# A change to a kernel

A Trainium2 kernel in Tile. Each change is traced through the code before it is run; then its result is given, and at the end why.

## The inputs

From the reference program:

~~~python
D_MODEL = 1024
BATCH = 1
SEQ = 256
DEPTH = 1
D_RNN = D_MODEL
RNN_BLOCKS = 8
RNN_BLOCK_W = D_RNN // RNN_BLOCKS
CONV_RNN = 4
RG_LRU_C = 8.0
DIFF_HEADS = 4
DIFF_HEAD_DIM = 64
DIFF_QK = DIFF_HEADS * 2 * DIFF_HEAD_DIM
DIFF_WIDTH = DIFF_HEADS * 2 * DIFF_HEAD_DIM
FOX_HEADS = 8
FOX_HEAD_DIM = 64
FOX_WIDTH = FOX_HEADS * FOX_HEAD_DIM
N_BUCKETS = 32
MAX_EXACT = N_BUCKETS // 2
MAX_DISTANCE = 128
Q_BLOCK = 128
D_FF = ((8 * D_MODEL // 3 + 127) // 128) * 128
CONV_FFN = 3
N_BRANCH = 3
EPS = 1e-6
IN_WIDTHS = (D_RNN, D_RNN, DIFF_QK, DIFF_QK, DIFF_WIDTH, FOX_WIDTH, FOX_WIDTH, FOX_WIDTH, FOX_HEADS, N_BRANCH * D_MODEL)
N_IN = int(sum(IN_WIDTHS))
IN_SPLITS = tuple(int(v) for v in np.cumsum(IN_WIDTHS)[:-1])
DEPTH_2 = 2
HEAD_DIM = 64
DIL_PATTERNS = ((128, 1), (512, 4), (2048, 16))
DIL_HEADS = 4
N_DIL_SUB = DIL_HEADS * len(DIL_PATTERNS)
DIL_QKV = N_DIL_SUB * HEAD_DIM
DIL_OUT = DIL_HEADS * HEAD_DIM
DIL_BLOCK = 64
WIN_HALF = 128
WIN_BLOCK = 128
def setup_inputs(seed=0):
    out = dict(first_inputs(seed))
    for name, value in second_inputs(seed + 1).items():
        if name != "x":
            out[name + "_2"] = value
    return out
def setup_inputs(seed=0):
    import zlib
    import numpy as np
    out = dict(_drawn_inputs(seed))
    spreads = {}
    factors = {'rg_b_r': 8.0,
     'rg_b_i': 8.0,
     'diff_lq1': 6.818,
     'diff_subln_g': 3.142,
     'gate_b': 5.478,
     'norm_mix_2': 2.96,
     'b_gate_2': 2.991,
     'sink_logit_2': 22.264,
     'norm_final_2': 7.691}
    for name, (base, spread) in spreads.items():
        noise = np.random.default_rng([zlib.crc32(name.encode()), seed]).standard_normal(out[name].shape)
        drawn = base * np.exp(spread * noise) if base else spread * noise
        out[name] = __import__('jax').numpy.asarray(drawn.astype(out[name].dtype))
    for name, factor in factors.items():
        out[name] = (out[name] * factor).astype(out[name].dtype)
    return out
~~~

## The kernel

This version passes the check below. Parts that the changes do not touch are left out, as marked.

~~~python
import math
from contextlib import ExitStack
import numpy as np
import concourse.bass as bass
import concourse.tile as tile
from concourse import mybir
from concourse._compat import with_exitstack
F32 = mybir.dt.float32
F32R = mybir.dt.float32r
AF = mybir.ActivationFunctionType
ALU = mybir.AluOpType
AX = mybir.AxisListType
PSUM = bass.MemoryType.PSUM
DRAM = bass.MemoryType.DRAM
P = 128
T = 256
D = 1024
KT = D // P
CH = 2048
NEG = -1.0e30
EPS = 1e-6
DFF_T = 22
def _places(widths):
    at, places = 0, {}
    for n, w in widths:
        places[n] = (at, w)
        at += w
    return places, at
PV, NPV = _places([("final_g", 8), ("norm_mix", 16), ("b_gate", 32), ("norm_ffn", 16), ("router", 512)])
P1, NP1 = _places([
    ("norm1_g", 8), ("conv_w", 32), ("conv_b", 8), ("b_r", 8), ("b_i", 8), ("rg_a", 8), ("subln", 1),
    ("gate_b", 24), ("norm2_g", 8), ("fconv_w", 132), ("fconv_b", 44), ("fox_b", 1), ("rel", 4), ("w_f", 64),
    ("cmask", 128), ("onehot", 384),
])
CV, NCV = _places([("ident", 128), ("ones_d", 1), ("ones_h", 1), ("slot", 32), ("sum4", 16)])
WIN_SLOPES = [2.0 ** (-8.0 * i / 16) for i in range(1, 17)]
DIL_SLOPES = [2.0 ** (-8.0 * i / 12) for i in range(1, 13)]
WIN_PAIRS = [(i, 4 + i) for i in range(4)] + [(8 + i, 12 + i) for i in range(4)]
R1, R2A, R2B, NSPLIT = 4, 5, 6, 3
ENDS = ((0, 512), (512, 256), (768, 256))
STOP = None
class _Stop(Exception):
    pass
class _Pool:
    def __init__(self, tc, **k):
        self.tc, self.k = tc, k
    def __enter__(self):
        self.p = self.tc.alloc_tile_pool(**self.k)
        return self.p
    def __exit__(self, *e):
        self.p.release()
@with_exitstack
def tile_net(ctx: ExitStack, tc: tile.TileContext, a, out, dbg=None):
    nc = tc.nc
    dbg = dbg or {}
    def dump(name, src):
        if name in dbg:
            nc.sync.dma_start(dbg[name], src)
        if STOP == name:
            raise _Stop
    cp = ctx.enter_context(_Pool(tc, name="const", bufs=1))
    hp = ctx.enter_context(_Pool(tc, name="act", bufs=1))
    qp = ctx.enter_context(_Pool(tc, name="work", bufs=1))
    sp = ctx.enter_context(_Pool(tc, name="split", bufs=NSPLIT))
    ring = ctx.enter_context(_Pool(tc, name="ring", bufs=R1, side="right"))
    x = hp.tile([P, KT, T], F32, name="x", tag="x")
    pv = cp.tile([P, NPV], F32, name="pv")
    cv = cp.tile([P, NCV], F32, name="cv")
    bc = cp.tile([P, 320], F32, name="bc")
    first = ring.tile([P, CH], F32, name="w", tag="w")
    p1 = None
    def start(pool):
        nonlocal p1
        p1 = pool.tile([P, NP1], F32, name="p1", tag="p1")
        vecs = P1["cmask"][0]
# ... lines 76 to 84 left out
    def vec(name, i=0, q0=0, q1=P):
        if name in PV:
            return pv[q0:q1, PV[name][0] + i : PV[name][0] + i + 1]
        return p1[q0:q1, P1[name][0] + i : P1[name][0] + i + 1]
    def con(name):
        at, w = CV[name]
        return cv[:, at : at + w]
    def one(name, q1=P):
        at, w = P1[name]
        return p1[:q1, at : at + w]
    ident = con("ident")
    eps = cp.tile([P, 1], F32, name="eps")
    nc.vector.memset(eps, EPS)
    def pairs(ps):
        return ps.rearrange("p (n t) -> p n t", n=2)
    turn = [0]
    def load(src):
        w = ring.tile([P, CH], F32, name="w", tag="w")
        nc.sync.dma_start(w, src)
        return w
    def split_w(sp, w, hf):
        s = slice(hf * 1024, hf * 1024 + 1024)
        wh = sp.tile([P, 1024], F32R, name="wh", tag="wh")
        wl = sp.tile([P, 1024], F32R, name="wl", tag="wl")
        nc.scalar.copy(wh, w[:, s])
        turn[0] += 1
        eng = nc.gpsimd if turn[0] % 2 == 0 else nc.vector
        eng.tensor_tensor(wl, w[:, s], wh.bitcast(F32), op=ALU.subtract)
        return wh, wl
    def mm3(ps, wh, wl, xh, xl, first, last):
        nc.tensor.matmul(ps, wh, xh, start=first, stop=False)
        nc.tensor.matmul(ps, wh, xl, start=False, stop=False)
        nc.tensor.matmul(ps, wl, xh, start=False, stop=last)
    def dense_tile(ps, wh, wl, h):
        for k in range(KT):
            b = slice(k * P, k * P + P)
            mm3(ps, wh[:, b], wl[:, b], h[0][:, k, :], h[1][:, k, :], k == 0, k == KT - 1)
    def dense_pair(ps, w, sp, h, begun=None):
        for n in range(2):
            wh, wl = begun if begun and n == 0 else split_w(sp, w, n)
            dense_tile(ps[:, n, :], wh, wl, h)
    def dense_tok(psA, psB, w, sp, h):
        hh, hl = h
        for hf in range(2):
            wh, wl = split_w(sp, w, hf)
            for t, ps in ((0, psA), (1, psB)):
                tk = slice(t * P, t * P + P)
                for kk in range(4):
                    k = hf * 4 + kk
                    b = slice(kk * 256, kk * 256 + 256)
                    mm3(ps, hh[:, k, tk], hl[:, k, tk], wh[:, b], wl[:, b], k == 0, k == KT - 1)
    def split_act(hi, lo, src):
        nc.scalar.copy(hi, src)
        nc.vector.tensor_tensor(lo, src, hi.bitcast(F32), op=ALU.subtract)
    def act_pair():
        return tuple(hp.tile([P, KT, T], F32R, name=f"H{c}", tag=f"H{c}") for c in "ab")
    def new_acc(name="acc"):
        return cp.tile([P, T], F32, name=name, tag=name, bufs=1)
    def square_in(acc, src, first, scale=1.0):
        if first:
            nc.scalar.activation(acc, src, AF.Square, scale=scale)
            return
        sq = cp.tile([P, T], F32, name="sq", tag="sq", bufs=2)
        nc.scalar.activation(sq, src, AF.Square, scale=scale)
        nc.vector.tensor_tensor(acc, acc, sq, op=ALU.add)
    def feed(h, k, gain):
        nc.scalar.activation(h[0][:, k, :], x[:, k, :], AF.Copy, scale=gain)
        nc.vector.scalar_tensor_tensor(
            h[1][:, k, :], x[:, k, :], gain, h[0][:, k, :].bitcast(F32), op0=ALU.mult, op1=ALU.subtract
        )
    def mean_tok(ps, o, acc):
        for t in range(2):
            nc.tensor.matmul(
                ps[:, o + t : o + t + 1], acc[:, t * P : t * P + P], con("ones_d"), start=True, stop=True
            )
    def over_sqrt(name, ms):
        r = cp.tile([P, 2], F32, name=name, tag=name, bufs=1)
        nc.scalar.activation(r, ms, AF.Sqrt, bias=eps)
        nc.vector.reciprocal(r, r)
        return r
    def rms_tok(acc, ps, name="rtok"):
        mean_tok(ps, 0, acc)
        return over_sqrt(name, ps[:, 0:2])
    def spread(ps, r, n=2):
        for t in range(n):
            nc.tensor.matmul(
                ps[:, t * P : t * P + P], r[:, t : t + 1].to_broadcast([P, P]), ident, start=True, stop=True
            )
    def rms_all(r, ps, name="rms"):
        spread(ps, r)
        R = cp.tile([P, T], F32, name=name, tag=name, bufs=1)
        nc.scalar.copy(R, ps[:, :T])
        return R
    def over_rms(dst, ps, R, n=2):
        nc.vector.tensor_tensor(dst, ps, R.unsqueeze(1).to_broadcast([P, n, T]), op=ALU.mult)
    def log1p_exp_neg_abs(tp, y, w, np_):
        def t(nm):
            return tp.tile([np_, w], F32, name=nm, tag=f"{nm}{w}", bufs=1)
# ... lines 183 to 195 left out
        return acc
    def gelu2(dst, u):
        nc.scalar.activation(dst, u, AF.Square, scale=math.sqrt(0.044715))
        nc.vector.scalar_tensor_tensor(dst, dst, 1.0, u, op0=ALU.add, op1=ALU.mult)
        nc.scalar.activation(dst, dst, AF.Tanh, scale=math.sqrt(2.0 / math.pi))
        nc.vector.scalar_tensor_tensor(dst, dst, 1.0, u, op0=ALU.add, op1=ALU.mult)
    def conv(dst, u, wname, bname, taps, stride, i):
        nc.scalar.activation(
            dst, u, AF.Identity, bias=vec(bname, i), scale=vec(wname, (taps - 1) * stride + i)
        )
        for s in range(1, taps):
            nc.vector.scalar_tensor_tensor(
                dst[:, s:], u[:, : T - s], vec(wname, (taps - 1 - s) * stride + i), dst[:, s:],
                op0=ALU.mult, op1=ALU.add,
            )
    def to_T(blocks, pp, dst):
        n = len(blocks)
        ps = pp.tile([P, 512], F32, name="ps_t", tag="t")
        for i, b in enumerate(blocks):
            nc.tensor.transpose(ps[:, i * P : i * P + P], b, ident)
        nc.scalar.copy(dst, ps[:, : n * P])
    def merge(M, i, tg, parts, tp, tags=("m0", "m1")):
        m0 = tp.tile([P, T], F32, name="m0", tag=tags[0], bufs=2)
        for b, ps in enumerate(parts):
            if b == 0:
                nc.vector.scalar_tensor_tensor(m0, tg[b], 1.0, ps, op0=ALU.add, op1=ALU.mult)
            else:
                m1 = tp.tile([P, T], F32, name="m1", tag=tags[1], bufs=2)
# ... lines 224 to 229 left out
    def first_block():
        with ExitStack() as es:
            def pool(name, bufs=1, **k):
                return es.enter_context(_Pool(tc, name=name, bufs=bufs, **k))
# ... lines 234 to 238 left out
            def psd():
                return pp.tile([P, 512], F32, name="ps_d", tag="d", bufs=3)
            def pss():
                return pp.tile([P, 512], F32, name="ps_s", tag="s", bufs=2)
            def psv():
                return pp.tile([P, 512], F32, name="ps_v", tag="v", bufs=1)
# ... lines 245 to 249 left out
            Y = yp.tile([P, 2, 16, T], F32R, name="Y", tag="Y")
            hb = rp.tile([P, 40], F32, name="hb", tag="hb")
# ... lines 252 to 254 left out
            Q = qp.tile([P, 6, 4, T], F32, name="Q", tag="Q")
# ... lines 256 to 258 left out
            nck = rp.tile([8, T], F32, name="nck", tag="nck")
            rms = rtok = None
            def decay():
# ... lines 262 to 266 left out
                with _Pool(tc, name="b1n", bufs=1) as tp:
                    wf = tp.tile([P, 2, 64], F32R, name="wf", tag="wf", bufs=1)
# ... lines 269 to 273 left out
                    fl = tp.tile([8, T], F32, name="fl", tag="fl", bufs=1)
# ... lines 275 to 279 left out
                    one8 = tp.tile([8, T], F32, name="one8", tag="one8", bufs=1)
                    nc.vector.memset(one8, 1.0)
                    nc.vector.tensor_tensor_scan(nck, one8, fl, 0.0, op0=ALU.mult, op1=ALU.add)
            def qk(dst, c0, mid=None):
                for i in range(2):
                    ps = pairs(psd())
                    if c0 + i == 0:
                        dense_pair(ps, first, sp, h, begun)
                    else:
                        dense_pair(ps, load(a["w_qk"][c0 + i]), sp, h)
                    if mid is not None and i == 0:
                        mid()
                    over_rms(dst[:, 2 * i : 2 * i + 2, :], ps, rms)
            def vv(dst, c0):
                for i in range(2):
                    psA, psB = psd(), psd()
                    dense_tok(psA[:, :T], psB[:, :T], load(a["w_v"][c0 + i]), sp, h)
                    for t, ps in ((0, psA), (1, psB)):
                        nc.scalar.activation(
                            dst[:, t, i * T : i * T + T], ps[:, :T], AF.Copy, scale=rtok[:, t : t + 1]
                        )
            qk(fq, 0, decay)
            with _Pool(tc, name="b1t", bufs=2, side="right", reuse_waits="tile") as tp:
                SEG = ((0, slice(0, 256)), (1, slice(256, 384)))
                def scores(qs, ks, kt):
                    pq = [pss(), pss()]
                    for qr, kr, o in ((slice(128, 256), slice(0, 256), 0), (slice(0, 128), slice(0, 128), 256)):
                        for c in range(2):
                            b = slice(64 * c, 64 * c + 64)
                            nc.tensor.matmul(
                                pq[c][:, o : o + kr.stop], qs[b, kt, qr], ks[b, kt, kr], start=True, stop=True
                            )
                    return pq
                def soft(z):
                    mx = tp.tile([P, 2, 2], F32, name="mx", tag="mx")
                    sm = tp.tile([P, 2, 2], F32, name="sm", tag="sm")
                    for t, s in SEG:
                        nc.vector.tensor_reduce(mx[:, t, :], z[:, :, s], axis=AX.X, op=ALU.max, negate=True)
                    for t, s in SEG:
                        for c in range(2):
                            nc.scalar.activation(
                                z[:, c, s], z[:, c, s], AF.Exp, bias=mx[:, t, c : c + 1], accum_out=sm[:, t, c : c + 1]
                            )
                    nc.vector.reciprocal(sm, sm)
                    return sm
                def blocks(zc):
                    return [zc[:, 256:384], zc[:, 0:128], zc[:, 128:256]]
                qk(fk, 2)
                vv(fv, 0)
                for j in range(4):
                    z = tp.tile([P, 2, 384], F32, name="z", tag="z")
                    pq = scores(fq, fk, j)
                    for c in range(2):
# ... lines 333 to 337 left out
                        cm = tp.tile([P, 384], F32, name="cm", tag="cm")
# ... lines 339 to 346 left out
                    for c in range(2):
                        for t, s in SEG:
                            nc.vector.tensor_scalar(z[:, c, s], z[:, c, s], rs[:, t, c : c + 1], None, op0=ALU.mult)
                        pt = tp.tile([P, 384], F32, name="pt", tag="pt")
# ... lines 351 to 361 left out
                lam = tp.tile([P, 4], F32, name="lam", tag="lam", bufs=1)
                lt = tp.tile([P, 64], F32, name="lt", tag="lt", bufs=1)
# ... lines 364 to 373 left out
                sg = tp.tile([P, 1], F32, name="sg", tag="sg", bufs=1)
                nc.vector.tensor_scalar(sg, vec("subln"), 1.0 - lam_init, None, op0=ALU.mult)
                scr = dp.tile([4, P, 384], F32, name="scr", tag="scr")
                for hd in range(4):
# ... lines 378 to 382 left out
                    rr = tp.tile([P, 384], F32, name="rr", tag="cm")
                    nc.vector.tensor_copy(rr, psr[:, :384])
                    nc.scalar.dma_start(scr[hd], rr)
                bias = tp.tile([P, 4, 384], F32, name="bias", tag="bias", bufs=1)
# ... lines 387 to 393 left out
                od = tp.tile([P, 4, T], F32, name="od", tag="od", bufs=1)
                orr = tp.tile([P, 8], F32, name="orr", tag="orr", bufs=1)
# ... lines 396 to 398 left out
                for hd in range(4):
                    z = tp.tile([P, 2, 384], F32, name="z", tag="z")
# ... lines 401 to 412 left out
                    pt = tp.tile([P, 384], F32, name="pt", tag="pt")
# ... lines 414 to 418 left out
                    sq = tp.tile([P, T], F32, name="osq", tag="osq", bufs=1)
# ... lines 420 to 436 left out
            with _Pool(tc, name="b1g", bufs=2, side="right", reuse_waits="tile") as gp:
                ca = rp.tile([P, 8], F32, name="ca", tag="ca", bufs=1)
                na = rp.tile([P, 8], F32, name="na", tag="na", bufs=1)
# ... lines 440 to 444 left out
                def rnn_tile(b):
                    q = b % 4
                    if q == 0:
                        for nm in ("ix", "ea", "vv", "gl"):
                            st[nm] = rp.tile([P, 4, T], F32, name=nm, tag=nm)
# ... lines 450 to 452 left out
                    u = rp.tile([P, 2, T], F32, name="u", tag="u", bufs=2)
                    over_rms(u, ps, rms)
                    gelu2(gl[:, q, :], u[:, 1, :])
                    xc = rp.tile([P, T], F32, name="xc", tag="xc", bufs=2)
                    conv(xc, u[:, 0, :], "conv_w", "conv_b", 4, 8, b)
                    rgw = rp.tile([P, 2, P], F32, name="rgw", tag="rgw", bufs=2)
# ... lines 459 to 471 left out
                    for i in range(0, 4, 2):
                        e2 = rp.tile([P, 2, T], F32, name="e2", tag="u", bufs=2)
# ... lines 474 to 485 left out
                def gate_tile(j):
                    i, jj = j % 3, j // 3
                    if i == 0:
                        tgs[jj] = gp.tile([P, 3, 2, T], F32, name="tg", tag=f"tg{jj}", bufs=1)
                    ps = pairs(psd())
                    dense_pair(ps, load(a["w_gate"][j]), sp, h)
                    tg = tgs[jj][:, i]
                    over_rms(tg, ps, rms)
                    for n in range(2):
                        c = 16 + 8 * i + 2 * jj + n
                        nc.scalar.activation(tg[:, n, :], tg[:, n, :], AF.Tanh, bias=hb[:, c : c + 1], scale=0.5)
# ... lines 497 to 499 left out
                M = qp.tile([P, 2, KT, T], F32R, name="M", tag="Q")
                for i in range(8):
                    w = load(a["w_br"][i])
                    pA, pB = psd(), psd()
                    outs = [pA[:, 0:T]] * 8 + [pA[:, T:]] * 4 + [pB[:, 0:T]] * 4
                    for hf in range(2):
                        wh, wl = split_w(sp, w, hf)
                        for kk in range(8):
                            k = hf * 8 + kk
                            bs = slice(kk * P, kk * P + P)
                            mm3(outs[k], wh[:, bs], wl[:, bs], Y[:, 0, k, :], Y[:, 1, k, :],
                                k in (0, 8, 12), k in (7, 11, 15))
# ... lines 512 to 514 left out
                for j in range(4):
                    add_out(a["w_out1"][j], j, sp, M, psd)
                    for k in (2 * j, 2 * j + 1):
                        square_in(acc, x[:, k, :], k == 0)
                        feed(h, k, vec("norm2_g", k))
                dump("x_mix", x)
            with _Pool(tc, name="b1f", bufs=2) as tp:
                Ah = yp.tile([P, DFF_T, T], F32R, name="Ah", tag="Y")
                Al = qp.tile([P, DFF_T, T], F32R, name="Al", tag="Q")
                for j in range(DFF_T):
                    ps = pairs(psd())
                    dense_pair(ps, load(a["w_up"][j]), sp, h)
                    if j == 0:
                        rms = rms_all(rms_tok(acc, psv()), psv())
                    up = tp.tile([P, 2, T], F32, name="up", tag="up")
                    over_rms(up, ps, rms)
                    u = tp.tile([P, 2, T], F32, name="u2", tag="u2")
                    for n in range(2):
                        conv(u[:, n, :], up[:, n, :], "fconv_w", "fconv_b", 3, 44, j + DFF_T * n)
                    gg = tp.tile([P, T], F32, name="fg", tag="fg")
# ... lines 535 to 539 left out
                gain = tp.tile([P, 8], F32, name="gain", tag="gain", bufs=1)
# ... lines 541 to 544 left out
                for c in range(11):
                    w = load(a["w_down1"][c])
                    for hf in range(2):
                        wh, wl = split_w(sp, w, hf)
                        for kk in range(8):
                            n, k = divmod(blk, DFF_T)
                            if k == 0:
                                ps = psd()
                            bs = slice(kk * P, kk * P + P)
                            mm3(ps[:, :T], wh[:, bs], wl[:, bs], Ah[:, k, :], Al[:, k, :], k == 0, k == DFF_T - 1)
                            if k == DFF_T - 1:
                                xo = tp.tile([P, T], F32, name="xo", tag="xo")
                                nc.vector.tensor_tensor(xo, ps[:, :T], x[:, n, :], op=ALU.add)
                                nc.scalar.copy(
                                    x[:, n, :].rearrange("p (r i) -> p r i", r=4), xo.rearrange(perm, r=4)
                                )
# ... lines 561 to 564 left out
        def stats(psv):
            ps = psv()
            mean_tok(ps, 0, acc)
            mean_tok(ps, 2, acc2)
            t1 = over_sqrt("rtok", ps[:, 0:2])
            ms = cp.tile([P, 2], F32, name="ms", tag="ms")
            nc.vector.tensor_tensor(ms, t1, ps[:, 2:4], op=ALU.mult)
            nc.vector.tensor_tensor(ms, ms, t1, op=ALU.mult)
            t2 = over_sqrt("rtok2", ms)
            nc.vector.tensor_tensor(t2, t2, t1, op=ALU.mult)
            r2 = rms_all(t2, psv(), "rms2")
            r1 = rms_all(t1, psv())
            def scale_x():
                for k in range(KT):
                    nc.vector.scalar_tensor_tensor(
                        x[:, k, :], x[:, k, :], vec("final_g", k), r1, op0=ALU.mult, op1=ALU.mult
                    )
                dump("x_b1", x)
            return r2, t2, scale_x
        return h, stats
    def add_out(src, j, sp, M, psd):
        w = load(src)
        for n in range(2):
            ps = psd()
            wh, wl = split_w(sp, w, n)
            dense_tile(ps[:, :T], wh, wl, (M[:, 0], M[:, 1]))
            nc.vector.tensor_tensor(x[:, 2 * j + n, :], ps[:, :T], x[:, 2 * j + n, :], op=ALU.add)
    def mixer(l, h, stats, w0=None):
        with ExitStack() as es:
            def pool(name, bufs=1, **k):
                return es.enter_context(_Pool(tc, name=f"m{l}{name}", bufs=bufs, reuse_waits="tile", **k))
            pp = pool("p", 2, space=PSUM)
            gates = es.enter_context(ExitStack())
            yp = gates.enter_context(_Pool(tc, name=f"m{l}y", bufs=1, reuse_waits="tile"))
            gp = gates.enter_context(_Pool(tc, name=f"m{l}g", bufs=1, reuse_waits="tile"))
            def psd():
                return pp.tile([P, 512], F32, name="ps_d", tag="d", bufs=3)
            def pss():
                return pp.tile([P, 512], F32, name="ps_s", tag="s", bufs=2)
            def psv():
                return pp.tile([P, 512], F32, name="ps_v", tag="v", bufs=1)
            att = es.enter_context(ExitStack())
            tp = att.enter_context(_Pool(tc, name=f"m{l}t", bufs=2, side="right", reuse_waits="tile"))
            far = tp.tile([P, 3, 512], F32, name="far", tag="far", bufs=1)
            hb = gp.tile([P, 16], F32, name="hb", tag="hb", bufs=1)
            at = PV["b_gate"][0] + 16 * l
            nc.vector.tensor_scalar(hb, pv[:, at : at + 16], 0.5, None, op0=ALU.mult)
            Y = yp.tile([P, 2, 10, T], F32R, name="Y", tag="Y")
            Q = qp.tile([P, 28, T], F32, name="Q", tag="Q")
            kw = tp.tile([P, 2, T], F32, name="kw", tag="kw", bufs=1)
            qw, vw = Q[:, 0:8], Q[:, 8:10]
            qa, ka = Q[:, 10:16], Q[:, 16:22]
            va = Q[:, 22:28].rearrange("p a t -> p (a t)").rearrange("p (t c) -> p t c", t=2)
            w1 = a["w_in2"]
            rms = rtok = after = None
            def qk(dst, c0, n, mid=False):
                nonlocal rms, rtok, after
                for i in range(n):
                    ps = pairs(psd())
                    dense_pair(ps, w0 if mid and w0 else load(w1[l, c0 + i]), sp, h)
                    if mid:
                        rms, rtok, after = stats(psv)
                    over_rms(dst[:, 2 * i : 2 * i + 2, :], ps, rms)
            def vv(dst, c0, n):
                for i in range(n):
                    psA, psB = psd(), psd()
                    dense_tok(psA[:, :T], psB[:, :T], load(w1[l, c0 + i]), sp, h)
                    for t, ps in ((0, psA), (1, psB)):
                        nc.scalar.activation(
                            dst[:, t, i * T : i * T + T], ps[:, :T], AF.Copy, scale=rtok[:, t : t + 1]
                        )
            qk(kw, 0, 1, True)
            vv(vw, 1, 1)
            nc.gpsimd.tensor_copy(far[:, 0, 0:1], rms[:, 0:1])
            nc.sync.dma_start(far, a["far"].rearrange("p (g k) -> p g k", g=3))
            if after:
                after()
            qk(qw, 2, 4)
            for j, pair in enumerate(WIN_PAIRS):
                z = tp.tile([P, 2, 512], F32, name="zw", tag="zw")
                kt = j // 4
                pq = [pss(), pss()]
                for t in range(2):
                    for c in range(2):
                        b = slice(64 * c, 64 * c + 64)
                        nc.tensor.matmul(
                            pq[c][:, t * T : t * T + T], qw[b, j, t * P : t * P + P], kw[b, kt, :],
                            start=True, stop=True,
                        )
                for c in range(2):
                    nc.vector.scalar_tensor_tensor(
                        z[:, c, :], far[:, 0], -8.0 * WIN_SLOPES[pair[c]], pq[c], op0=ALU.mult, op1=ALU.add
                    )
                mx = tp.tile([P, 4], F32, name="mx", tag="mx")
                sm = tp.tile([P, 4], F32, name="sm", tag="sm")
                es_ = tp.tile([P, 4], F32, name="es", tag="es")
                sk = bc[:, 256 + 32 * l + 4 * j : 256 + 32 * l + 4 * j + 4]
                zf = z.rearrange("p c (t k) -> p (c t) k", t=2)
                nc.vector.tensor_reduce(mx, zf, axis=AX.X, op=ALU.max)
                nc.vector.scalar_tensor_tensor(mx, mx, 0.125, sk, op0=ALU.mult, op1=ALU.max)
                nc.vector.tensor_tensor(es_, sk, mx, op=ALU.subtract)
                nc.vector.tensor_scalar(mx, mx, -1.0, None, op0=ALU.mult)
                nc.scalar.activation(es_, es_, AF.Exp)
# ... lines 668 to 672 left out
                nc.vector.reciprocal(sm, sm)
                po = psv()
                pts = []
                for c in range(2):
# ... lines 677 to 679 left out
                    pt = tp.tile([P, 512], F32, name="pt", tag="pt", bufs=3)
                    to_T([zf[:, 2 * c + t, k * P : k * P + P] for k in range(2) for t in range(2)], pp, pt)
                    pts.append(pt)
                for k in range(2):
                    for c in range(2):
                        kvh = pair[c] // 4
                        nc.tensor.matmul(
                            po[64 * c : 64 * c + 64, :T], vw[:, k, kvh * 64 : kvh * 64 + 64],
                            pts[c][:, k * T : k * T + T], start=k == 0, stop=k == 1,
                        )
                split_act(Y[:, 0, 2 + j], Y[:, 1, 2 + j], po[:, :T])
            dump(f"ob{l}", Y[:, :, 2:10].bitcast(F32))
            qk(qa, 6, 3)
            qk(ka, 9, 3)
            vv(va, 12, 3)
            for j in range(2):
                pts = []
                for c in range(2):
                    s = 2 * j + c
                    b = slice(64 * c, 64 * c + 64)
                    pt = tp.tile([P, 2, 4, P], F32, name="pd", tag="pd")
                    pts.append(pt)
                    for t in range(2):
                        tk = slice(t * P, t * P + P)
                        z = tp.tile([P, 512], F32, name="zd", tag="zd")
                        ps = pss()
                        parts = ((s, slice(0, T), slice(0, T)), (4 + s, slice(256, 384), tk), (8 + s, slice(384, 512), tk))
                        for n, o, kr in parts:
                            nc.tensor.matmul(ps[:, o], qa[b, n // 2, tk], ka[b, n // 2, kr], start=True, stop=True)
                        for n, o, kr in parts:
                            nc.vector.scalar_tensor_tensor(
                                z[:, o], far[:, 1 + t, o], -8.0 * DIL_SLOPES[n], ps[:, o], op0=ALU.mult, op1=ALU.add
                            )
                        mx = tp.tile([P, 1], F32, name="md", tag="md")
                        sm = tp.tile([P, 1], F32, name="sd", tag="sd")
# ... lines 715 to 719 left out
                        to_T([z[:, i * P : i * P + P] for i in range(4)], pp, pt[:, t].rearrange("p i q -> p (i q)"))
                po = psv()
                for c in range(2):
                    s = 2 * j + c
                    o = po[64 * c : 64 * c + 64, :]
                    for k in range(2):
                        nc.tensor.matmul(
                            o[:, :T], va[:, k, s * 64 : s * 64 + 64], pts[c][:, :, k, :], start=k == 0, stop=False
                        )
                    for i in range(2):
                        n = 4 + 4 * i + s
                        for t in range(2):
                            nc.tensor.matmul(
                                o[:, t * P : t * P + P], va[:, t, n * 64 : n * 64 + 64], pts[c][:, t, 2 + i, :],
                                start=False, stop=i + t == 2,
                            )
                split_act(Y[:, 0, j], Y[:, 1, j], po[:, :T])
            dump(f"oa{l}", Y[:, :, 0:2].bitcast(F32))
            att.close()
            r2a = late.enter_context(_Pool(tc, name=f"e{l}a", bufs=2 * R2A, side="right", reuse_waits="tile"))
            xl = Experts(l, r2a)
            xl.prefetch(R2A + 4)
            tg = gp.tile([P, 2, KT, T], F32, name="tg", tag="tg", bufs=1)
            for j in range(4):
                for i in range(2):
                    ps = pairs(psd())
                    dense_pair(ps, load(w1[l, 15 + 2 * j + i]), sp, h)
                    over_rms(tg[:, i, 2 * j : 2 * j + 2, :], ps, rms)
                    for k in (2 * j, 2 * j + 1):
                        nc.scalar.activation(
                            tg[:, i, k, :], tg[:, i, k, :], AF.Tanh, bias=hb[:, 8 * i + k : 8 * i + k + 1], scale=0.5
                        )
            M = qp.tile([P, 2, KT, T], F32R, name="M", tag="Q")
            blk = 0
            for i in range(8):
                ps = psd()
                for k in range(10):
                    if blk % 16 == 0:
                        w = load(a["w_br2"][l, blk // 16])
                    if blk % 8 == 0:
                        wh, wl = split_w(sp, w, blk // 8 % 2)
                    bs = slice((blk % 8) * P, (blk % 8) * P + P)
                    mm3(ps[:, 0:T] if k < 2 else ps[:, T:], wh[:, bs], wl[:, bs],
                        Y[:, 0, k, :], Y[:, 1, k, :], k in (0, 2), k in (1, 9))
                    blk += 1
                merge(M, i, [tg[:, 0, i, :], tg[:, 1, i, :]], [ps[:, 0:T], ps[:, T:]], gp)
            gates.close()
            xl.r2b = late.enter_context(_Pool(tc, name=f"e{l}b", bufs=R2B, reuse_waits="tile"))
            xl.prefetch(R2B)
            acc = new_acc()
            xg = hp.tile([P, KT, T], F32, name="xg", tag="Ha")
            at = PV["router"][0] + 256 * l
            pl = pss()
            for j in range(4):
                add_out(a["w_out2"][l, j], j, sp, M, psd)
                for k in (2 * j, 2 * j + 1):
                    nc.vector.tensor_scalar(xg[:, k, :], x[:, k, :], vec("norm_ffn", 8 * l + k), None, op0=ALU.mult)
                    square_in(acc, x[:, k, :], k == 0)
                if j == 2:
                    nc.scalar.activation(cp.tile([P, 1], F32, name="far1", tag="far1"), acc[:, 0:1], AF.Sqrt)
# ... lines 780 to 787 left out
            lp = cp.tile([P, T], F32, name="lp", tag="sq", bufs=2)
            nc.scalar.copy(lp, pl[:, :T])
            rt = rms_tok(acc, psv())
            pls = pss()
            for t in range(2):
                nc.tensor.matmul(
                    pls[:, 16 * t : 16 * t + 16], lp[:, t * P : t * P + P], con("sum4"), start=True, stop=True
                )
            lg = cp.tile([P, 2, 16], F32, name="lg", tag="lg")
            for t in range(2):
                nc.vector.tensor_scalar(
                    lg[:, t, :], pls[:, 16 * t : 16 * t + 16], rt[:, t : t + 1], None, op0=ALU.mult
                )
        return xl, xg, lg, rt
    class Experts:
        def __init__(self, l, r2a):
            self.l, self.r2a, self.r2b = l, r2a, None
            self.todo, self.have = [], []
            self.n = 0
            for g in range(4):
                for name in ("gate", "up", "down"):
                    if name == "down" and g == 3:
                        for c0, cn in ENDS:
                            for k0, kn in ((0, 4), (4, 4)) if cn == 512 else ((0, 8),) if c0 + cn < D else ((0, 4), (4, 2), (6, 2)):
                                self.todo += [(name, 4 * g + e, k0, kn, c0, cn) for e in range(4)]
                        continue
                    if name == "gate" and g == 0:
                        self.todo += [(name, e, k, 1, 0, D) for k in range(2) for e in range(4)]
                    for k0 in range(2 if name == "gate" and g == 0 else 0, KT, 2):
                        self.todo += [(name, 4 * g + e, k0, 2, 0, D) for e in range(4)]
            self.turns = ["a"] * R2A + ["b"] * R2B + ["r"] * R1 + ["s"] * NSPLIT
            self.turn = 4
        def load(self):
            name, e, k0, kn, c0, cn = self.todo[len(self.have)]
            src = a[f"w_expert_{name}"][self.l, e, k0 * P : (k0 + kn) * P, c0 : c0 + cn]
            if kn == 1:
                where = "a"
            else:
                where = self.turns[self.turn % len(self.turns)]
                self.turn += 1
            if where in "as":
                hf = max(1, kn // 2)
                w = []
                for i in range(kn // hf):
                    if where == "a":
                        t = self.r2a.tile([P, hf, cn], F32, name="wa", tag="w2")
                    else:
                        t = sp.tile([P, hf, cn], F32, name="ws", tag=("wh", "wl")[i])
                    nc.sync.dma_start(t, src[i * hf * P : (i + 1) * hf * P].rearrange("(k p) n -> p k n", p=P))
                    w += [t[:, k] for k in range(hf)]
            else:
                p, tag = {"r": (ring, "w"), "b": (self.r2b, "w3")}[where]
                t = p.tile([P, kn, cn], F32, name="we", tag=tag)
                nc.sync.dma_start(t, src.rearrange("(k p) n -> p k n", p=P))
                w = [t[:, k] for k in range(kn)]
            self.have.append(w)
        def prefetch(self, n):
            for _ in range(n):
                self.load()
        def take(self):
            i = self.n
            self.n += 4
            while len(self.have) < self.n:
                self.load()
            _, _, k0, kn, c0, cn = self.todo[i]
            return k0, kn, c0, cn, self.have[i : i + 4]
    def experts(l, last, xl, xg, lg, rt):
        nonlocal x
        with ExitStack() as es:
            pp = es.enter_context(_Pool(tc, name=f"e{l}p", bufs=1, space=PSUM, reuse_waits="tile"))
            W = qp.tile([P, 7, D], F32, name="W", tag="Q")
            xes = [W[:, i].rearrange("p (k s) -> p k s", k=KT) for i in (0, 1)]
            ths = [W[:, 2, 512 * i : 512 * i + 512] for i in (0, 1)]
            hT = W[:, 3].rearrange("p (k s) -> p k s", k=KT)
            SG = W[:, 3].rearrange("p (t e s) -> p t e s", t=2, e=16)
            ye = W[:, 4]
            wk, one, sel, pos = [W[:16, 4, T * i : T * i + T] for i in range(4)]
            S = W[:, 5].rearrange("p (t e s) -> p t e s", t=2, e=16)
            ng = W[:, 6]
            def small(name, p, n):
                return cp.tile([p, n], F32, name=name, tag=name)
            def bank(tag, bufs):
                return pp.tile([P, 512], F32, name=f"ps_{tag}", tag=tag, bufs=bufs)
# ... lines 871 to 898 left out
            pt_ = cp.tile([P, 2, 16], F32, name="ptk", tag="ptk")
# ... lines 900 to 907 left out
            ht = hp.tile([P, 2, D], F32, name="ht", tag="Hb")
# ... lines 909 to 916 left out
            if last:
# ... lines 918 to 924 left out
                xt = hp.tile([P, 2, D], F32, name="xt", tag="x")
# ... lines 926 to 932 left out
            XB = hp.tile([P, 2, 4, T], F32, name="XB", tag="Ha")
            SGT = XB[:, 0] if last else W[:, 6].rearrange("p (g t) -> p g t", g=4)
# ... lines 935 to 937 left out
            def gates_T():
                for q in range(2):
                    ps = bank("t", 1)
                    for i in range(4):
                        g, t = 2 * q + i // 2, i % 2
                        nc.tensor.transpose(ps[:, i * P : i * P + P], SGf[:, t, g * P : g * P + P], ident)
                    nc.scalar.copy(SGT[:, 2 * q : 2 * q + 2, :], ps.rearrange("p (g t) -> p g t", g=2))
            def grouped(lhs, banks, c_lo=0, c_n=D, ahead=None):
                done = 0
                while done < KT * c_n:
                    k0, kn, c0, cn, ws = xl.take()
                    for kk in range(kn):
                        if ahead and (k0 + kk) % 2 == 1:
                            ahead(k0 + kk + 1)
                        k = k0 + kk
                        for c in range(0, cn, 512):
                            n = min(512, cn)
                            for e in range(4):
                                nc.tensor.matmul(
                                    banks[(c0 + c - c_lo) // 512][32 * e : 32 * e + 32, :n],
                                    lhs[:, k, 32 * e : 32 * e + 32], ws[e][kk][:, c : c + n],
                                    start=k == 0, stop=k == KT - 1,
                                )
                    done += kn * cn
            def gather(g, k0):
                if k0 == KT:
                    return
                ps = bank("t", 1)
                for i in range(2):
                    k = k0 + i
                    for t in range(2):
                        nc.tensor.matmul(
                            ps[:, i * P : i * P + P], ht[:, t, k * P : k * P + P], Sf[:, t, g * P : g * P + P],
                            start=t == 0, stop=t == 1,
                        )
                nc.scalar.copy(xes[g % 2][:, k0 : k0 + 2, :], ps[:, :T].rearrange("p (k s) -> p k s", k=2))
            if not last:
                acc = new_acc()
                h = None
            ss = cp.tile([P, 2, len(ENDS)], F32, name="fss", tag="fss")
            def piece_out(g, i, c0, cn, E):
                s = slice(c0, c0 + cn)
                nc.vector.tensor_copy(ye[:, s], E[:, :cn])
                if not last:
                    for j in range(c0 // 256, (c0 + cn) // 256):
                        ps = bank("o", 1) if g < 3 else bank("g", 2)
                        for q in range(2):
                            f = 2 * j + q
                            nc.tensor.matmul(
                                ps[:, q * T : q * T + T], ye[:, f * P : f * P + P], SGT[:, g, :], start=True, stop=True
                            )
                        nc.vector.tensor_tensor(
                            x[:, 2 * j : 2 * j + 2, :], pairs(ps), x[:, 2 * j : 2 * j + 2, :], op=ALU.add
                        )
                        if g == 3:
# ... lines 993 to 996 left out
                for t in range(2):
                    ps = bank("o", 1) if g < 3 else bank("g", 2)
                    nc.tensor.matmul(ps[:, :cn], SGT[:, g, t * P : t * P + P], ye[:, s], start=True, stop=True)
                    nc.vector.tensor_tensor(xt[:, t, s], ps[:, :cn], xt[:, t, s], op=ALU.add)
                    if g == 3:
# ... lines 1002 to 1007 left out
            for g in range(4):
                xe = xes[g % 2]
                gather(g, 0)
                G = [bank("g", 2) for _ in range(2)]
# ... lines 1012 to 1014 left out
                U = [bank("u", 2) for _ in range(2)]
                grouped(xe, U)
                for n in range(2):
                    th = ths[n]
                    s = slice(512 * n, 512 * n + 512)
                    nc.scalar.activation(th, G[n], AF.Tanh, scale=0.5)
                    nc.vector.scalar_tensor_tensor(th, th, 1.0, G[n], op0=ALU.add, op1=ALU.mult)
                    nc.vector.scalar_tensor_tensor(hd[:, s], th, 0.5, U[n], op0=ALU.mult, op1=ALU.mult)
                    ps = bank("t", 1)
                    for i in range(4):
                        f = 4 * n + i
                        nc.tensor.transpose(ps[:, i * P : i * P + P], hd[:, f * P : f * P + P], ident)
                    nc.scalar.copy(hT[:, 4 * n : 4 * n + 4, :], ps.rearrange("p (k s) -> p k s", k=4))
                if g < 3:
                    E = [bank("e", 2) for _ in range(2)]
                    grouped(hT, E)
                    for n in range(2):
                        piece_out(g, n, 512 * n, 512, E[n])
                else:
                    if not last:
                        h = act_pair()
                    for i, (c0, cn) in enumerate(ENDS):
                        if not last and c0 + cn == D:
                            w0 = load(a["w_in2"][l + 1, 0])
                        E = bank("e", 2)
                        grouped(hT, [E], c0, cn)
                        piece_out(g, i, c0, cn, E)
            if not last:
                dump(f"x_moe{l}", x)
                def stats(psv):
                    rtok = rms_tok(acc, psv())
                    return rms_all(rtok, psv()), rtok, None
                return h, stats, w0
            rows = out[0].rearrange("(i r) f -> r i f", r=4)
            for t in range(2):
                fr = small(f"fr{t}", P, 1)
                nc.vector.tensor_reduce(fr, ss[:, t], axis=AX.X, op=ALU.add)
                nc.scalar.activation(fr, fr, AF.Sqrt, bias=eps, scale=1.0 / D)
                nc.vector.reciprocal(fr, fr)
                nc.vector.tensor_scalar(xt[:, t, :512], xt[:, t, :512], fr, None, op0=ALU.mult)
                nc.scalar.activation(xt[:, t, 512:], xt[:, t, 512:], AF.Copy, scale=fr)
                for r in range(2):
                    (nc.sync if t == 0 else nc.scalar).dma_start(rows[2 * t + r], xt[64 * r : 64 * r + 64, t, :])
    try:
        state = first_block()
# ... lines 1060 to 1064 left out
def _fm(w):
    m = w.shape[1] // 256
    return w.reshape(8, P, m, 2, P).transpose(2, 1, 3, 0, 4).reshape(m, P, CH)
def _tm(w):
    m = w.shape[1] // 256
    return w.reshape(8, P, m, 256).transpose(2, 1, 0, 3).reshape(m, P, CH)
def _flat(w):
    k, n = w.shape[0] // P, w.shape[1] // P
    b = w.reshape(k, P, n, P).transpose(2, 0, 1, 3).reshape(k * n // 16, 16, P, P)
    return b.transpose(0, 2, 1, 3).reshape(-1, P, CH)
def _cols(v):
    return v.reshape(-1, P).T
def _put(array, places, name, v):
    at, w = places[name]
    array[: v.shape[0], at : at + w] = v
def _constants():
# ... lines 1081 to 1085 left out
    _put(c, CV, "sum4", np.tile(np.eye(32, 16), (4, 1)))
# ... lines 1087 to 1089 left out
    def far(ok, d):
        return np.where(ok, d, 1e30)
# ... lines 1092 to 1101 left out
    for j in range(383):
        d = 255 - j
        if d < 0:
            oh[32, j] = 1
        else:
            b = d if d < 16 else min(31, 16 + int(
                np.float32(np.log(np.float32(d) / np.float32(16))) / np.float32(math.log(8.0)) * np.float32(16)
            ))
            oh[b, j] = 1
    return c, cmask, oh, np.concatenate(far_c, 1).astype(np.float32)
def _pack(i):
# ... lines 1113 to 1120 left out
    def put(name, v):
        _put(pv if name in PV else p1, PV if name in PV else P1, name, v)
    put("norm1_g", _cols(i["norm1_g"]))
    put("conv_w", _cols(i["rnn_conv_w"]))
# ... lines 1125 to 1158 left out
    gates = gt.reshape(D, 3, 4, 256).transpose(0, 2, 1, 3).reshape(D, 3072)
# ... lines 1160 to 1170 left out
        qa, ka, va, qw, kw, vw, gt = [w[:, s[n] : s[n + 1]] for n in range(7)]
        qw = qw.reshape(D, 16, 64)[:, order].reshape(D, D)
# ... lines 1173 to 1182 left out
def kernel(**inputs):
# ... lines 1184 to 1189 left out
    for name, v in packed.items():
        v = np.ascontiguousarray(v)
        arrays[f"in_{name}_dram"] = v
        args[name] = nc.dram_tensor(f"in_{name}_dram", v.shape, mybir.dt.from_np(v.dtype), kind="ExternalInput").ap()
    out = nc.dram_tensor("out_0_dram", (1, T, D), F32, kind="ExternalOutput").ap()
# ... lines 1195 to 1199 left out
~~~

## The check

Each version is built for the chip and then run in the instruction-level simulator with its race detector on. The run must end, and the outputs must be finite and agree with the reference within bounds. A version can fail by a data race, a semaphore race, a deadlock, NaN or inf, wrong values, a read of memory that it has not written, or a refusal by the build. The simulator fills memory that was never written with NaN and refuses most reads of bytes that still belong to an earlier tile. Tile gives a tile its slot at its first write; tiles of one tag take their slots in the order in which the code first writes them, while other ready work may be reordered; a deadlock over slots is found when the kernel is built.

## Change 1, to the kernel above

~~~diff
--- before.py
+++ after.py
@@ -596,7 +596,6 @@
             pp = pool("p", 2, space=PSUM)
             gates = es.enter_context(ExitStack())
             yp = gates.enter_context(_Pool(tc, name=f"m{l}y", bufs=1, reuse_waits="tile"))
-            gp = gates.enter_context(_Pool(tc, name=f"m{l}g", bufs=1, reuse_waits="tile"))
             def psd():
                 return pp.tile([P, 512], F32, name="ps_d", tag="d", bufs=3)
             def pss():
@@ -606,25 +605,51 @@
             att = es.enter_context(ExitStack())
             tp = att.enter_context(_Pool(tc, name=f"m{l}t", bufs=2, side="right", reuse_waits="tile"))
             far = tp.tile([P, 3, 512], F32, name="far", tag="far", bufs=1)
-            hb = gp.tile([P, 16], F32, name="hb", tag="hb", bufs=1)
+            hb = yp.tile([P, 16], F32, name="hb", tag="hb", bufs=1)
             at = PV["b_gate"][0] + 16 * l
             nc.vector.tensor_scalar(hb, pv[:, at : at + 16], 0.5, None, op0=ALU.mult)
             Y = yp.tile([P, 2, 10, T], F32R, name="Y", tag="Y")
             Q = qp.tile([P, 28, T], F32, name="Q", tag="Q")
-            kw = tp.tile([P, 2, T], F32, name="kw", tag="kw", bufs=1)
-            qw, vw = Q[:, 0:8], Q[:, 8:10]
-            qa, ka = Q[:, 10:16], Q[:, 16:22]
-            va = Q[:, 22:28].rearrange("p a t -> p (a t)").rearrange("p (t c) -> p t c", t=2)
+            vw = Q[:, 0:2]
+            qa, ka = Q[:, 2:8], Q[:, 8:14]
+            va = Q[:, 14:20].rearrange("p a t -> p (a t)").rearrange("p (t c) -> p t c", t=2)
             w1 = a["w_in2"]
             rms = rtok = after = None
-            def qk(dst, c0, n, mid=False):
-                nonlocal rms, rtok, after
+            def qk(dst, c0, n):
                 for i in range(n):
                     ps = pairs(psd())
-                    dense_pair(ps, w0 if mid and w0 else load(w1[l, c0 + i]), sp, h)
-                    if mid:
-                        rms, rtok, after = stats(psv)
+                    dense_pair(ps, load(w1[l, c0 + i]), sp, h)
                     over_rms(dst[:, 2 * i : 2 * i + 2, :], ps, rms)
+            HALF = (slice(0, 64), slice(64, 128))
+            def parts_q(dst, w):
+                ps = pairs(psd())
+                dense_pair(ps, w, sp, h)
+                tmp = tp.tile([P, 2, T], F32, name="tmp", tag="tmp")
+                over_rms(tmp, ps, rms)
+                for c in range(2):
+                    me, other = HALF[c], HALF[1 - c]
+                    nc.scalar.copy(dst[me, :, c, :], tmp[me])
+                    nc.vector.tensor_tensor(
+                        dst[other, :, c, :], tmp[me], dst[me, :, c, :].bitcast(F32), op=ALU.subtract
+                    )
+            def parts_k(kh, kl, w, mid=None):
+                ps = pairs(psd())
+                dense_pair(ps, w, sp, h)
+                if mid:
+                    mid()
+                tmp = tp.tile([P, 2, T], F32, name="tmp", tag="tmp")
+                over_rms(tmp, ps, rms)
+                for c in range(2):
+                    me, other = HALF[c], HALF[1 - c]
+                    nc.scalar.copy(kh[me, :, c, :], tmp[me])
+                    nc.vector.tensor_tensor(kl[me], tmp[me], kh[me, :, c, :].bitcast(F32), op=ALU.subtract)
+                    nc.scalar.copy(kh[other, :, c, :], tmp[me])
+            def score(ps, q, kh, kl, c):
+                nc.tensor.matmul(ps, q, kh, start=True, stop=False)
+                nc.tensor.matmul(ps, q[HALF[c]], kl[HALF[c]], start=False, stop=True)
+            def norm():
+                nonlocal rms, rtok, after
+                rms, rtok, after = stats(psv)
             def vv(dst, c0, n):
                 for i in range(n):
                     psA, psB = psd(), psd()
@@ -633,23 +658,25 @@
                         nc.scalar.activation(
                             dst[:, t, i * T : i * T + T], ps[:, :T], AF.Copy, scale=rtok[:, t : t + 1]
                         )
-            qk(kw, 0, 1, True)
+            qw = tp.tile([P, 8, 2, T], F32R, name="qw", tag="qw", bufs=1)
+            kh = tp.tile([P, 2, 2, T], F32R, name="kh", tag="kh", bufs=1)
+            kl = tp.tile([P, 2, T], F32R, name="kl", tag="kl", bufs=1)
+            parts_k(kh, kl, w0 or load(w1[l, 0]), norm)
             vv(vw, 1, 1)
             nc.gpsimd.tensor_copy(far[:, 0, 0:1], rms[:, 0:1])
             nc.sync.dma_start(far, a["far"].rearrange("p (g k) -> p g k", g=3))
             if after:
                 after()
-            qk(qw, 2, 4)
+            for i in range(4):
+                parts_q(qw[:, 2 * i : 2 * i + 2], load(w1[l, 2 + i]))
             for j, pair in enumerate(WIN_PAIRS):
                 z = tp.tile([P, 2, 512], F32, name="zw", tag="zw")
                 kt = j // 4
                 pq = [pss(), pss()]
                 for t in range(2):
                     for c in range(2):
-                        b = slice(64 * c, 64 * c + 64)
-                        nc.tensor.matmul(
-                            pq[c][:, t * T : t * T + T], qw[b, j, t * P : t * P + P], kw[b, kt, :],
-                            start=True, stop=True,
+                        score(
+                            pq[c][:, t * T : t * T + T], qw[:, j, c, t * P : t * P + P], kh[:, kt, c], kl[:, kt], c
                         )
                 for c in range(2):
                     nc.vector.scalar_tensor_tensor(
@@ -739,6 +766,7 @@
             r2a = late.enter_context(_Pool(tc, name=f"e{l}a", bufs=2 * R2A, side="right", reuse_waits="tile"))
             xl = Experts(l, r2a)
             xl.prefetch(R2A + 4)
+            gp = gates.enter_context(_Pool(tc, name=f"m{l}g", bufs=1, reuse_waits="tile"))
             tg = gp.tile([P, 2, KT, T], F32, name="tg", tag="tg", bufs=1)
             for j in range(4):
                 for i in range(2):
@@ -1035,6 +1063,7 @@
                         h = act_pair()
                     for i, (c0, cn) in enumerate(ENDS):
                         if not last and c0 + cn == D:
+                            xl.prefetch(len(xl.todo) - len(xl.have))
                             w0 = load(a["w_in2"][l + 1, 0])
                         E = bank("e", 2)
                         grouped(hT, [E], c0, cn)
~~~

### Trace

1. The hunks in order.
 - Hunk 1 drops the early `gp` pool.
 - Hunk 2 puts `hb` in `yp`, drops `kw`, renumbers the views of `Q` (`vw` 0:2, `qa` 2:8, `ka` 8:14, `va` 14:20), strips `mid` from `qk`, and adds `HALF`, `parts_q`, `parts_k`, `score` and `norm`, with a new tag `tmp` of two buffers.
 - Hunk 3 adds `qw`, `kh` and `kl` (F32R, pool `tp`), fills them, and replaces the window score matmul by `score`, two matmuls into `pq[c]`.
 - Hunk 4 opens `gp` after `xl.prefetch(R2A + 4)`.
 - Hunk 5 loads all remaining expert weights before `w0`.

2. Lifetime of `hb` and `gp`. `hb` is written by `nc.vector.tensor_scalar(hb, pv[...])` and last read by the gate Tanh, before `gates.close()`. `yp` lives until that close. `gp` has its first users in `tg` and then `merge(..., gp)`, both after the new opening. On the left side `gp` sits on `yp`, and `gates` closes it first; `r2a` is on the right side, so left stack order holds. No earlier name uses `gp`.

3. Does the larger `tp` fit? Bytes per partition: `far` 6144, `zw` 8192, three small tags 192, `pt` 6144, `pd` 8192, `zd` 4096, `md` and `sd` 128, `qw` 8·2·256·4 = 16384, `kh` 4096, `kl` 2048, `tmp` 4096. The sum is 59712. Around it: `hp` 24576, `Q` 28672, `sp` 3·8192 = 24576, `ring` 32768, `Y` 20480, `hb` 64. That gives 190848. `cp` prints about 10.5 KB of visible tiles, plus small ones partly unseen. The total is near 202 KB against about 208 KiB.
 The expert phase is heavier: 110592 + `r2a` 40960 + `r2b` 49152 = 200704 before `cp`, about 9.8 KB above the mixer's 190848, with the same `cp`. That phase's pools are untouched and built, so the mixer fits with room. The gate phase holds what it held before.

4. Views of `Q`. `vw` is 2·256 per partition and `vv(vw, 1, 1)` writes `dst[:, t, 0:256]` for t = 0, 1, all of it. `qa` and `ka` get 3 trips of two columns: 0:2, 2:4, 4:6, all six. `va` is 6·256 = 1536, viewed as 2 × 768, and three trips of `vv` cover 0:768. The slices 2:8, 8:14 and 14:20 are disjoint; 20:28 is neither written nor read.

5. `parts_k`, run by hand. `w0 or load(w1[l, 0])`: layer 0 loads, layer 1 takes `w0`. After `dense_pair`, `mid()` is `norm`, which sets `rms, rtok, after` through `nonlocal`; then `over_rms(tmp, ps, rms)` reads the new `rms`. For c = 0, `kh[0:64, :, 0]` takes the rounded `tmp[0:64]`, `kl[0:64]` the remainder, and `kh[64:128, :, 0]` a copy of `tmp[0:64]`. For c = 1 the halves swap. Every byte of `kh` (2·2·256) and of `kl` is written before `score`. `rtok` is set before `vv`, and `rms` before the GpSimd copy into `far`.

6. `parts_q`. `dst = qw[:, 2*i : 2*i + 2]` is [128, 2, 2, 256]. Trip i = 0 fills j = 0, 1; trip 3 fills j = 6, 7. `dst[me, :, c, :]` is [64, 2, 256], as is `tmp[me]`. The high part lies on `me`, the low part on `other`. For c = 0, 1 all 128 partitions are covered.

7. Are the shifted partitions legal? `tensor_tensor(dst[other, :, c, :], tmp[me], dst[me, :, c, :].bitcast(F32))` has both SBUF inputs starting at the same partition, 0 or 64, and the output at the other. The Trainium skill's Vector engine page ties the refusal and the hang to two SBUF inputs that start in different quadrants, and tracks the output's quadrant separately from the inputs'. So neither condition is met. `nc.scalar.copy(kh[other...], tmp[me])` has one input; starts 0 and 64 with 64 lanes stay within 128. The Trainium skill states no equality of input and output partitions for that copy, so a small doubt stays.

8. Are the in-place halves ordered? The subtract reads `dst[me]`, which ScalarE wrote; that is a read after write on a tile, and Tile emits the semaphore. Nothing here is inside a critical section.

9. Is the arithmetic that of q·k? First matmul: contraction over 128 partitions, qh·kh on `me` plus ql·kh on `other`. Second: `q[HALF[c]]` is qh on 64 partitions against `kl[HALF[c]]`. The sum is qh·kh + ql·kh + qh·kl, the same three terms as `mm3`. The missing ql·kl is of second order. `kh[other]` rounds the same `tmp[me]` by the same copy, so both halves agree. `kt = j // 4` selects the same column of k as before.

10. Operands of `score`: stationary `qw[:, j, c, t*P:...]` [128, 128], moving `kh[:, kt, c]` [128, 256], output 256 fp32 columns of one bank. The second has K = 64 from partition 0 or 64, allowed row starts. All are F32R, each written by an op with F32R output, as `wh` and `wl` are.

11. Do accumulation bits or row tiles clash? In bank `pq[0]` the order is t = 0: start, stop; then t = 1: start, stop. `start=True` of t = 1 clears the bits for the whole bank, but t = 0 has had its last add, and data are not cleared. The Trainium skill's PSUM page says different row tiles may not write one bank at once. Here bank c sees only the full-height tile and the half at 64c; these share rows. The half at 0 goes to bank 0 and the half at 64 to bank 1, with a full tile between them. No two disjoint row tiles meet in a bank.

12. Bank count: `d` 3, `s` 2, `v` 1, `t` 2, eight as before. `parts_k` holds one `d` bank while `stats` uses `psv`; no nested wait on `d`.

13. Hunk 5: can the slots close a cycle? Group 3 of `down` has 8, 4 and 12 entries. `take` leaves `have` equal to `n` by then, so the call loads 12. Entries that advance `turn`: 44 + 96 + 32 + 12 = 184, so `turn` = 188, and 188 mod 18 = 8. The twelve places are b, b, b, r, r, r, r, s, s, s, a, a: at most 6 b, 4 r, 3 s and 5 a are available. Their predecessors were all consumed by matmuls already traced.
 `w0` is then the fifth ring tile and waits for the first r, entry 3, whose matmuls come in the following `grouped`. Those matmuls need only the 12 loads ahead of `w0` on the sync queue. Nothing they need stands behind `w0`. The wait ends.
 The later `take` calls find `len(have)` not below `n` and load nothing; `len(todo)` is not exceeded.

14. Reused space. `gp` now may lie where `tp` lay, and its first `tg` write must follow `tp`'s readers. The pool carries `reuse_waits="tile"`, as `r2a` does over the same area, and the readers are all traced before `att.close()`. They depend on nothing in `gp`.

15. Weighing. No fault was found on the printed lines. The riskiest new access is the 64-partition `score` matmul at row 64, adding into the bank of the full-height one; step 11 closes it, since `HALF[c]` keeps one half per bank and queue order holds for tiles that share rows. Second is the shifted ScalarE copy, for which no printed rule objects. The forecast is a pass.

Verdict before the run: it passes the check (chance of passing: 84 in 100).

### Result

The version passed the check.

## Why change 1 passed

A near version deadlocked:

~~~text
DeadlockException: Deadlock detected!
Tile we_10560 (needed by I-10561, InstDMACopy from kernel.py::841) is waiting for a slot of tag 'w' of pool 'ring' (bufs=3); all of that tag's slots are held by w_10529, we_10556, we_10558.
Tile wh_10635 (needed by I-10637, InstTensorCopy from kernel.py::109) is waiting for a slot of tag 'wh' (without tag= or offset=, a tile's tag is its name) of pool 'split' (bufs=3); all of that tag's slots are held by ws_10562, ws_10574, ws_10578.
If the tiles on a line above must be live at the same time, raise bufs= for their tag or give some of them another tag.
  line 1195, in kernel: with _tile.TileContext(nc) as tc:
~~~

From that version to this one (the hunks that bear on the fault; 6 others are left out):

~~~diff
--- before.py
+++ after.py
@@ -37,5 +37,5 @@
 DIL_SLOPES = [2.0 ** (-8.0 * i / 12) for i in range(1, 13)]
 WIN_PAIRS = [(i, 4 + i) for i in range(4)] + [(8 + i, 12 + i) for i in range(4)]
-R1, R2A, R2B, NSPLIT = 3, 6, 6, 3
+R1, R2A, R2B, NSPLIT = 4, 5, 6, 3
 ENDS = ((0, 512), (512, 256), (768, 256))
 STOP = None
@@ -1036,4 +1064,5 @@
                     for i, (c0, cn) in enumerate(ENDS):
                         if not last and c0 + cn == D:
+                            xl.prefetch(len(xl.todo) - len(xl.have))
                             w0 = load(a["w_in2"][l + 1, 0])
                         E = bank("e", 2)
~~~

The easiest place to break is the `ring` slot shared by `w0` and the last expert pieces. The rule is in the message: a tile waits while its tag's slots are held.

In the near version R1 = 3, so turns are 6 a, 6 b, 3 r, 3 s. The last twelve loads start at 188 mod 18 = 8 and go to b, b, b, b, r, r, r, s, s, s, a, a. `w0` was loaded before them and is `w_10529`: among the ring tiles of this phase only `load` gives the name `w`, while the expert pieces are named `we`. The first two r tiles fill the ring and `we_10560` waits. Those two serve `kn` = 2 entries, so freeing them needs `kk` = 1 matmuls, which follow a `kk` = 0 matmul on `we_10560`. `w0` is freed only by `split_w`, whose `wh_10635` waits on three `ws` tiles. Their matmuls also come after that one. The cycle is closed.

Here `xl.prefetch(len(xl.todo) - len(xl.have))` places all twelve first, so `w0` waits for a ring tile whose matmuls need nothing behind it. R1 = 4 also breaks the cycle: the turns become b, b, b, r, r, r, r, and the first r belongs to the (0, 4) piece, released early. The kernel before change 1 has R1 = 4 without that prefetch and passes. Prefetch with R1 = 3 is not run.

The trace in hindsight. The forecast was right. Step 13 decided it: 44 + 96 + 32 + 12 = 184, 188 mod 18 = 8, and nothing the last matmuls need stands behind `w0`. It did not note that four ring slots already kept the kernel before the change free of the cycle. Step 3 rested partly on unseen `cp` tiles; the build settles the space. Step 7's doubt on the ScalarE copy to shifted partitions is settled for the build and simulator only; no chip run is shown.

To carry over. When a load for the next phase shares a slot ring with loads of the current one, list which tile takes each slot in first-write order. Then check that the early tile's release does not need slots freed only by work still waiting on that ring.
